# A change to a kernel

A Trainium2 kernel in raw Bass. Each change is traced through the code before it is run; then its result is given, and at the end why.

## The inputs

From the reference program:

~~~python
D_MODEL = 2048
BATCH = 1
SEQ = 256
DEPTH = 1
CHUNK = 64
Q_BLOCK = 128
HEAD_DIM = 128
D_MIX = D_MODEL
D_SB = D_MIX // 2
D_CH = D_MIX - D_SB
N_HEADS_SB = D_SB // HEAD_DIM
N_HEADS_CH = D_CH // HEAD_DIM
LEFT_CHUNKS = 8
BAND = LEFT_CHUNKS + 1
REL_CLIP = 256
N_REL = REL_CLIP + CHUNK
D_IN = 4 * D_SB + 4 * D_CH
NORM_EPS = 1e-6
NEG_BIG = -1e30
MLA_NOPE = 128
MLA_ROPE = 64
MLA_V = 128
MLA_HEADS = D_MODEL // MLA_V
MLA_Q_RANK = 768
MLA_KV_RANK = 512
MLA_QK = MLA_NOPE + MLA_ROPE
ROPE_THETA = 10000.0
SWA_HEAD_DIM = 64
SWA_HEADS = D_MODEL // SWA_HEAD_DIM
SWA_KV_HEADS = 4
SWA_GROUP = SWA_HEADS // SWA_KV_HEADS
WINDOW = 128
BLOCK = 128
REL_BUCKETS = 32
REL_MAX_DIST = 128
D_FF = 5632
CONV_WIDTH = 3
EPS = 1e-6
NEG = -1e30
MLA_IN = MLA_Q_RANK + MLA_KV_RANK + MLA_ROPE
SWA_Q = SWA_HEADS * SWA_HEAD_DIM
SWA_KV = SWA_KV_HEADS * SWA_HEAD_DIM
N_BRANCH = 2
IN_COLS = MLA_IN + SWA_Q + 2 * SWA_KV + N_BRANCH * D_MODEL
_drawn_inputs = setup_inputs
def setup_inputs(seed=0):
    out = dict(first_inputs(seed))
    for name, value in second_inputs(seed + 1).items():
        if name != "x":
            out[name + "_2"] = value
    return out
def setup_inputs(seed=0):
    import zlib
    import numpy as np
    out = dict(_drawn_inputs(seed))
    spreads = {}
    factors = {'norm_g': 6.122,
     'q_norm_g': 8.0,
     'k_norm_g': 8.0,
     'rel_bias': 8.0,
     'g_q_lat_2': 50.392,
     'g_kv_lat_2': 23.096,
     'sinks_2': 56.128,
     'conv_b_2': 200.0,
     'c_2': 3.509,
     'w_ada_2': 3.298,
     'b_ada_2': 8.0,
     'g_pre_mix_2': 8.0,
     'g_post_mix_2': 8.0,
     'w_in_2': 4.818,
     'w_uq_2': 5.144,
     'w_ukv_2': 4.839,
     'rel_bias_2': 44.38,
     'w_o_2': 4.82,
     'g_pre_ffn_2': 8.0,
     'g_post_ffn_2': 8.0,
     'w_up_2': 4.689,
     'conv_w_2': 4.679,
     'w_down_2': 4.686}
    for name, (base, spread) in spreads.items():
        noise = np.random.default_rng([zlib.crc32(name.encode()), seed]).standard_normal(out[name].shape)
        drawn = base * np.exp(spread * noise) if base else spread * noise
        out[name] = __import__('jax').numpy.asarray(drawn.astype(out[name].dtype))
    for name, factor in factors.items():
        out[name] = (out[name] * factor).astype(out[name].dtype)
    return out
~~~

## The kernel

This version passes the check below. Parts that the changes do not touch are left out, as marked.

~~~python
from contextlib import ExitStack, contextmanager
import numpy as np
import concourse.bass as bass
from concourse import mybir
F32 = mybir.dt.float32
F32R = mybir.dt.float32r
BF16 = mybir.dt.bfloat16
ALU = mybir.AluOpType
ACT = mybir.ActivationFunctionType
AX = mybir.AxisListType
ds = bass.ds
P = 128
SEQ = 256
ST = SEQ // P
D = 2048
KT = D // P
PANEL = 512
SLOTS = KT // 2
AHEAD = 3
RING = 4
# ... lines 21 to 24 left out
CHUNK = 64
REL_CLIP = 256
N_REL = REL_CLIP + CHUNK
MLA_H, ROPE, Q_RANK, KV_RANK = 16, 64, 768, 512
QT, VT = Q_RANK // P, KV_RANK // P
LAT = Q_RANK + KV_RANK + ROPE
# ... lines 31 to 39 left out
SH1, SC1, GT1, SH2, SC2, GT2 = range(6)
class Tally:
    def __init__(self, eng, credits):
        self.eng, self.credits = eng, credits
# ... lines 44 to 47 left out
        if self.i is not None and key in self.stride:
# ... lines 49 to 52 left out
    def ready(self, sem, k=1):
        return self._next(("ready", sem.name), k) + self.credits.get(sem.name, 0)
# ... lines 55 to 59 left out
    def loop(self, n, **strides):
        keys = {}
        for name, k in strides.items():
            what, sem = name.split("_", 1)
            keys[(what, sem)] = k
        before = dict(self.count)
        with self.eng.Fori(0, n) as i:
            self.i, self.stride = i, keys
            yield i
            self.i = None
        for key in {*self.count, *keys}:
            moved = self.count.get(key, 0) - before.get(key, 0)
            if moved != keys.get(key, 0):
                raise ValueError(f"{key}: moved {moved}, stride {keys.get(key, 0)}")
            self.count[key] = before.get(key, 0) + n * moved
def block_kernel(nc, x, norm_g, w_in, q_norm_g, k_norm_g, rel_bias, w_out, c_2, w_ada_2, b_ada_2,
# ... lines 76 to 79 left out
    with ctx:
# ... lines 81 to 83 left out
        credits = {"chunk_used": RING, "acc_free0": 1, "acc_free1": 1,
# ... lines 85 to 100 left out
        ada_raw = sb("ada_raw", [P, 2, 1024])
        arena = sb("arena", [P, 19584])
# ... lines 103 to 107 left out
        ADA_1 = arena[:, 12288:12288 + 2 * D]
        ADA_SC2 = arena[:, 16384:16384 + D]
        PARAM = arena[:, 16384:16384 + 768].rearrange("p (t n) -> p t n", t=6)
        QN_T = arena[:, 0:MLA_H * SEQ]
        QR = rows(4096, MLA_H * ROPE)
        KN_T = arena[:, 6144:6144 + MLA_H * SEQ]
        V = rows(10240, MLA_H * HD)
        LATR = rows(6144, LAT)
# ... lines 116 to 118 left out
        X_SQ = arena[:, 6144:6144 + 1024]
        MIX = rows(4096, D)
        G_MIX = arena[:, 8192:8192 + D]
        G_FFN = arena[:, 4096:4096 + D]
        H_FFN = rows(6144, D)
        YT = arena[:, 6144:6144 + FT * SEQ].rearrange("p (f t) -> p f t", f=FT)
# ... lines 125 to 131 stand in the diff
        s_sb = sb("s_sb", [P, 2, 384])
        pT = sb("pT", [P, 2, 384])
        bias = sb("bias", [P, 1024])
# ... lines 135 to 148 left out
        silu_c = sb("silu_c", [P, KT])
# ... lines 150 to 157 left out
        GATES = (rows(18432, PANEL), rows(12288, PANEL))
# ... lines 159 to 166 left out
        B_UP1 = 4
# ... lines 168 to 187 left out
        acc_free = [sem("acc_free0"), sem("acc_free1")]
# ... lines 189 to 191 left out
        ada_done = sem("ada_done")
# ... lines 193 to 206 left out
        x2_ready = sem("x2_ready")
# ... lines 208 to 227 left out
        acc_zeroed, row_landed, ffn_row_landed = sem("acc_zeroed"), sem("row_landed"), sem("ffn_row_landed")
# ... lines 229 to 235 left out
        def give(eng, *names):
            for name in names:
                eng.nop().then_inc(semaphores[name], credits[name])
# ... lines 239 to 252 left out
        DVE_PANEL = dict(ready_hi_ready=8)
# ... lines 254 to 260 left out
        X_PIECES = ((0, 256), (256, 512), (512, 1024), (1024, 1536), (1536, D))
# ... lines 262 to 264 left out
        B_ROT = 4
        B_SPREAD = 4
        def due(slot, after, start, before):
            j, odd = divmod(slot - after, 2)
            who = start if j >= 0 else before
            return None if odd or who is None else (*who, j % 4)
        FINAL_ORDER = ((0, 0), (0, 1), (0, 2), (0, 3), (1, 0), (1, 2), (1, 1), (1, 3))
        BY_PE = ((1, 2), (1, 3))
        N_PANELS = 16 + 4 + 3 + 1 + 4 + 4 + 4 + 4
        UQ, N_UQ, N_UKV = 4 * (HD + ROPE), 4 * QT, 4 * VT
        @block.sync
        def _(sp):
            T = Tally(sp, credits)
            n_raw, n_ada, n_bias = [0], [0], [0]
            def load(src, first=False):
                m = n_raw[0]
                n_raw[0] += 1
                if not first:
# ... lines 283 to 292 left out
            def load_ada(row, c0):
                j = n_ada[0] % 2
                n_ada[0] += 1
                sp.wait_ge(ada_done, T.free(ada_done))
                sp.dma_start(ada_raw[:, j, :], w_ada_2[0, ds(row, P), ds(c0, 1024)]).then_inc(ada_landed[j], 16)
            def panel(w, c0, following, beside=None, width=PANEL, block=lambda j: j):
                for slot in range(SLOTS):
                    if slot + RING < SLOTS:
                        load_chunk(w, block(slot + RING), c0, width=width)
                    else:
                        following(slot + RING - SLOTS)
                    if beside is not None:
                        beside(slot)
            def panels(n, w, c0, following, beside=None, block=lambda j: j, **strides):
                strides = dict(ready_lo_ready=8, **strides)
                if n > 1:
                    with T.loop(n - 1, **strides) as i:
                        panel(w, i * PANEL + c0, lambda j: load_chunk(w, block(j), i * PANEL + (c0 + PANEL)),
                              None if beside is None else lambda slot: beside(i, slot), block=block)
                last = c0 + PANEL * (n - 1)
                panel(w, last, following, None if beside is None else lambda slot: beside(n - 1, slot), block=block)
            def upto(w, c0, block=lambda j: j):
                return lambda j: load_chunk(w, block(j), c0)
            def turned(j):
                return (j + SLOTS // 2) % SLOTS
            W_IN, W_OUT, W_IN2, W_O = w_in[0], w_out[0], w_in_2[0], w_o_2[0]
# ... lines 319 to 323 left out
            def g1_ada(kt0):
                def beside(i, slot):
                    if slot % 2 == 0:
                        load_ada(i * P + kt0 * P, (SH1, SC1)[slot // 4] * D + 1024 * (slot // 2 % 2))
                return beside
            def chunk_bias(h):
# ... lines 330 to 332 left out
                for q0 in (0, CHUNK):
                    first, end = 2 * P * b + CHUNK - q0, 2 * P * (b + 1)
                    src = bass.AP(rel_bias.tensor, h * N_REL, [[1, CHUNK], [1, end - first]])
                    sp.dma_start(bias[q0:q0 + CHUNK, first:end], src).then_inc(bias_landed[b], 16)
# ... lines 337 to 349 left out
            def ada_piece(part, kt0, last=None):
                def beside(i, slot):
                    if last is not None and i is last:
                        slot = {5: 6, 6: 7}.get(slot, slot)
                    if slot % 2 == 0:
                        load_ada(i * (2 * P) + (kt0 + slot // 4) * P, part * D + 1024 * (slot // 2 % 2))
                return beside
            panels(4, W_OUT, 0, upto(W_IN2, 0), ada_piece(SC2, 0, 3), block=turned, free_ada_done=4)
            C_KVS = LAT + SWA_H * SWA_D
            sc2 = ada_piece(SC2, 8)
            panel(W_IN2, 0, upto(W_IN2, PANEL), lambda slot: sc2(0, slot))
            panel(W_IN2, PANEL, lambda j: load_chunk(W_IN2, j, 2 * PANEL, width=LAT - 2 * PANEL), lambda slot: sc2(1, slot))
            panel(W_IN2, 2 * PANEL, upto(W_IN2, C_KVS), lambda slot: sc2(2, slot), LAT - 2 * PANEL)
            def load_uq(j):
                load(w_uq_2[0, P * (j % QT):P * (j % QT + 1), UQ * (j // QT):UQ * (j // QT + 1)])
            def load_ukv(j):
                load(w_ukv_2[0, P * (j % VT):P * (j % VT + 1), 1024 * (j // VT):1024 * (j // VT + 1)])
# ... lines 367 to 380 stand in the diff
                src = w_up_2[0, 4 * P * (j // 2):4 * P * (j // 2 + 1), ds(c0 + (j % 2) * FF, 2 * P)]
# ... lines 382 to 388 stand in the diff
                        load_up(slot + RING, p * 256)
                    elif last:
                        load_down(slot // 2 - 2, slot % 2)
                    else:
                        load_up(slot + RING - SLOTS, p * 256 + 256)
                    if kt is not None and slot in (1, 5):
                        load_ada(kt * P, GT2 * D + 1024 * (slot // 4))
            up_panel(0)
            with T.loop(KT, ready_lo_ready=8, free_ada_done=2) as i:
                up_panel(i + 1, i)
            with T.loop(4, ready_lo_ready=8) as i:
                up_panel(i + (KT + 1))
            up_panel(21, last=True)
            with T.loop(FT // 2 - 2, ready_lo_ready=4) as i:
                for j in range(2):
                    for half in range(2):
                        load_down(i * 2 + (2 + j), half)
# ... lines 406 to 408 left out
            for k, (s, b) in enumerate(FINAL_ORDER):
                cols = slice(PANEL * b, PANEL * (b + 1))
                if (s, b) in BY_PE:
                    sp.wait_ge(fin_act, BY_PE.index((s, b)) + 1)
                else:
                    sp.wait_ge(fin_ready, sum(p not in BY_PE for p in FINAL_ORDER[:k + 1]))
# ... lines 415 to 417 left out
        def _(pool):
# ... lines 419 to 437 left out
            nc.gpsimd.memset(ADA_1, 0.0).then_inc(acc_zeroed, 1)
# ... lines 439 to 449 left out
            nc.gpsimd.memset(ADA_SC2, 0.0).then_inc(acc_zeroed, 1)
# ... lines 451 to 457 left out
            pool.wait_ge(acc_free[1], credits["acc_free1"] + 9)
            pool.wait_ge(qk_transposed, credits["qk_transposed"] + N_B)
# ... lines 460 to 465 left out
            pool.wait_ge(s_read, credits["s_read"] + N_B)
# ... lines 467 to 470 left out
            def rope(dst, src, heads, done):
# ... lines 472 to 480 left out
                nc.gpsimd.tensor_tensor(dst[:, :, 0:w], dst[:, :, 0:w], tmp_r[:, :, 0:w], ALU.add).then_inc(done, 1)
            T.skip(pool_step, 15)
            pool.wait_ge(mod_ready, 2)
            nc.gpsimd.memset(ADA_SH2[0], 0.0).then_inc(acc_zeroed, 1)
# ... lines 485 to 492 left out
            pool.wait_ge(acc_free[1], credits["acc_free1"] + 16 + 4 + 3)
            pool.wait_ge(mask_ready, 2)
            pool.wait_ge(acc_zeroed, 3)
# ... lines 496 to 511 left out
            pool.wait_ge(o_ready, credits["o_ready"] + N_B + MLA_H // 2)
            nc.gpsimd.memset(ADA_GT1, 0.0).then_inc(acc_zeroed, 1)
# ... lines 514 to 521 left out
            pool.wait_ge(acc_free[1], credits["acc_free1"] + 16 + 4 + 4 + 1)
# ... lines 523 to 531 left out
            pool.wait_ge(s_read, credits["s_read"] + N_B + MLA_H)
            for n in range(SWA_H // 2):
                if n:
                    stage_swa(n // 4, n % 4)
                else:
                    window_bias(0)
# ... lines 538 to 544 stand in the diff
            nc.gpsimd.dma_start(B_MIX, bass.AP(b_ada_2.tensor, GT1 * D, [[0, P], [1, D]])).then_inc(row_landed, 16)
            for s in range(ST):
# ... lines 547 to 553 stand in the diff
        @block.scalar
        def _(act):
            T = Tally(act, credits)
            n = [0]
            def split(width=PANEL):
                m = n[0]
                n[0] += 1
                act.wait_ge(landed[m % RING], T.ready(landed[m % RING], 16))
                act.wait_ge(chunk_used, T.free(chunk_used))
                nc.scalar.activation(part_of(w_hi, m, width), part_of(raw, m, width), ACT.Copy).then_inc(hi_ready, 1)
# ... lines 564 to 567 left out
            def square(src, total, scratch=None):
                width = src.shape[-1]
                dst = s_sb[:, :, :].rearrange("p a b -> p (a b)")[:, 0:width] if scratch is None else scratch[:, 0:width]
# ... lines 571 to 589 left out
            def scaled_unit(u, units, before, gain, shift, banks):
                j, tiles = units[u]
                act.wait_ge(rows_T, T.ready(rows_T))
                if u > 1:
                    act.wait_ge(aT_ready, before + u - 1)
# ... lines 595 to 643 left out
            def squares_b(p):
                for s in range(ST):
                    act.wait_ge(acc_free[s], T.ready(acc_free[s]))
                    for j in range(PANEL // HD):
                        nc.scalar.activation(full[:, 0:HD], QKV_B[:, s, ds(p * PANEL + j * HD, HD)], ACT.Square,
                                             accum_out=mean_b[:, s, ds(p * (PANEL // HD) + j, 1)]).then_inc(act_step, 1)
# ... lines 650 to 679 left out
            def copy_out(dst, chunks=SLOTS, row_scale=None):
                for s in range(ST):
                    products(s, chunks)
                    d = dst(s)
                    nc.scalar.activation(d, PS[:, s, 0:d.shape[-1]], ACT.Copy,
                                         scale=row_scale(s) if row_scale else 1.0).then_inc(acc_free[s], 1)
# ... lines 686 to 688 left out
            def gate(func, gates=GATES[1], row_scale=None):
                act.wait_ge(gates_used, T.free(gates_used))
                for s in range(ST):
                    products(s)
                    nc.scalar.activation(gates[:, s, :], PS[:, s, :], func,
                                         scale=row_scale(s) if row_scale else 1.0).then_inc(acc_free[s], 1)
            SP_ = ACT_PANEL
            norm = (lambda k: col[:, C_NORM + k:C_NORM + k + 1], lambda k: zero_c[:])
            def x_square(s, half):
                for j in range(3 + 2 * half):
                    act.wait_ge(x_landed[j], 16)
                nc.scalar.activation(X_SQ, X[:, s, 1024 * half:1024 * (half + 1)], ACT.Square,
                                     accum_out=squares[:, 2 * s + half:2 * s + half + 1]).then_inc(act_step, 1)
# ... lines 702 to 704 left out
            nc.scalar.activation(silu_c[:], col[:, C_C:C_C + KT], ACT.Exp, scale=-1.0).then_inc(silu_ready, 1)
# ... lines 706 to 770 left out
            def panel(start=None, before=None, func=None, gates=GATES[1], ahead=0, more=0):
                for slot in range(SLOTS):
                    if slot >= ahead:
                        split()
                    if func is not None and slot == (SLOTS - 1 if start else SLOTS - 2):
                        table_for(func)
                    if slot == SLOTS - 1 and func is not None:
                        gate(func, gates, inv_x if func == ACT.Silu else None)
                        for _ in range(more):
                            split()
                        if func == ACT.Silu:
                            nc.scalar.preload_act_table_set("natural_log_exp_and_others")
                    heads(slot, start, before)
# ... lines 784 to 807 left out
            def x1_squares(p):
                for s in range(ST):
                    act.wait_ge(acc_free[s], T.ready(acc_free[s]))
# ... lines 811 to 819 left out
            def last_x1_square(s):
                act.wait_ge(acc_free[s], T.ready(acc_free[s]))
# ... lines 822 to 846 left out
            for slot in range(SLOTS):
                if slot == SLOTS - 1:
                    for s in range(ST):
                        products(s)
                        nc.scalar.activation(KR[:, s, :], PS[:, s, LAT - 2 * PANEL - ROPE:LAT - 2 * PANEL], ACT.Copy)
                        nc.scalar.activation(LATR[:, s, 2 * PANEL:LAT], PS[:, s, 0:LAT - 2 * PANEL], ACT.Copy)\
                            .then_inc(acc_free[s], 1)
# ... lines 854 to 861 left out
            for e in range(2):
                part = slice(ROPE * e, ROPE * (e + 1))
# ... lines 864 to 866 left out
            for g in range(4):
                for k in range(QT):
# ... lines 869 to 877 left out
                    if g == 0 and k < 4:
                        part, s = divmod(k, ST)
                        act.wait_ge(acc_free[s], 1 + 16 + 4 + 3)
# ... lines 881 to 898 left out
            HEADS4 = dict(ready_qk_transposed=4, free_scores_done=4, ready_nm_full=4, ready_p_transposed=4,
# ... lines 900 to 918 left out
            def gained_squares(p, rows=range(ST)):
                for s in rows:
                    act.wait_ge(acc_free[s], 1 + N_PANELS - 4 + p + 1)
# ... lines 922 to 1012 left out
            act.wait_ge(y_done, credits["y_done"] + FT)
# ... lines 1014 to 1038 left out
        def _(dve):
            T = Tally(dve, credits)
            n = [0]
            def split(width=PANEL):
                m = n[0]
                n[0] += 1
                dve.wait_ge(hi_ready, T.ready(hi_ready))
                nc.vector.tensor_tensor(part_of(w_lo, m, width), part_of(raw, m, width),
                                        part_of(w_hi, m, width).bitcast(F32), ALU.subtract).then_inc(lo_ready, 1)
# ... lines 1048 to 1057 left out
            def gated(s, squares=False):
                if squares:
                    dve.wait_ge(gate_ready, T.ready(gate_ready))
                else:
                    dve.wait_ge(acc_free[s], T.ready(acc_free[s]))
# ... lines 1063 to 1066 left out
            def copy_out(dst, chunks=SLOTS):
                for s in range(ST):
                    products(s, chunks)
                    d = dst(s)
                    nc.vector.tensor_copy(d, PS[:, s, 0:d.shape[-1]]).then_inc(acc_free[s], 1)
            def scaled_out(dst):
                for s in range(ST):
                    products(s)
                    nc.vector.tensor_scalar(dst(s), PS[:, s, :], stat[:, 8 + s:9 + s], None, ALU.mult)\
                        .then_inc(acc_free[s], 1)
            def gate_out(p):
                for s in range(ST):
                    gated(s)
# ... lines 1080 to 1093 stand in the diff
                dve.wait_ge(ada_cols, T.ready(ada_cols))
                columns = PS[:, B_MOD, :].rearrange("p (k n) -> p k n", k=KT)[:, :, 0]
                nc.vector.tensor_tensor(mod[:, part, :], columns, mod[:, part, :], ALU.add)\
                    .then_inc(mod_ready, 1)
                T.skip(mod_ready)
            def mod_sums(part, bank):
                dve.wait_ge(ada_cols, T.ready(ada_cols))
                total = tmp_b[:, 0, :]
                link(nc.vector.tensor_reduce(total, PS[:, bank:bank + 4, :].rearrange("p b (k n) -> p (b k) n", k=4),
                                             AX.X, ALU.add))
                nc.vector.tensor_tensor(mod[:, part, :], total, col[:, C_ADA + KT * part:C_ADA + KT * (part + 1)],
                                        ALU.add).then_inc(mod_ready, 1)
                T.skip(mod_ready)
            def gain(j, g, part):
                dve.wait_ge(mod_ready, T.ready(mod_ready, 0))
                nc.vector.scalar_tensor_tensor(out=gains[:, j, :], in0=mod[:, part, :], scalar=1.0,
                                               in1=col[:, g:g + KT], op0=ALU.add, op1=ALU.mult).then_inc(mod_ready, 1)
# ... lines 1111 to 1125 left out
            def row_mean(at, first, parts):
# ... lines 1127 to 1129 left out
                nc.vector.tensor_scalar(v, v, 1.0 / D, EPS, ALU.mult, ALU.add).then_inc(std_ready, 1)
# ... lines 1131 to 1180 left out
            def softmax(kind, scale, i=None, j=None):
# ... lines 1182 to 1210 left out
                if kind == "swa":
                    nc.vector.scalar_tensor_tensor(
                        out=smx[:, 4:8].rearrange("p (t e) -> p t e", t=ST), in0=top, scalar=-1.0,
                        in1=minus_sink[:, :, ds(i * 8 + 2 * j, 2)], op0=ALU.mult, op1=ALU.min).then_inc(nm_full, 1)
# ... lines 1215 to 1252 left out
            ADA = dict(ready_ada_landed0=32, ready_ada_landed1=32, ready_ada_done=4)
            DP = dict(**DVE_PANEL, ready_acc_ready=1, ready_chunk_used=8)
# ... lines 1255 to 1263 left out
            def ada_piece(acc, p, slot, kt0):
                if slot % 2 == 0:
                    ada(acc, slot // 2 % 2, p * 2 + (kt0 + slot // 4))
# ... lines 1267 to 1283 left out
            dve.wait_ge(acc_zeroed, 1)
# ... lines 1285 to 1310 left out
            nc.vector.tensor_scalar(v, v, 1.0 / HD, EPS, ALU.mult, ALU.add).then_inc(mean_b_ready, 1)
# ... lines 1312 to 1361 left out
            dve.wait_ge(gates_used, credits["gates_used"] + 4)
            nc.vector.nop().then_inc(rows_ready, 2)
            OUTP = dict(**DP, **ADA)
            dve.wait_ge(acc_zeroed, 2)
            def add_out(c0, bank=0, rows=range(ST)):
                dve.wait_ge(x_again, 32)
                for s in rows:
                    products(s)
                    nc.vector.tensor_tensor(X[:, s, ds(c0, PANEL)], X[:, s, ds(c0, PANEL)], PS[:, bank + s, :],
                                            ALU.add).then_inc(acc_free[s], 1)
# ... lines 1372 to 1407 left out
            ada_piece(ADA_SC2, 0, 0, 8)
            rest_of_first_panel(lambda slot: ada_piece(ADA_SC2, 0, slot, 8))
            for p in (1, 2):
                for slot in range(SLOTS):
                    split(lat_width(p * SLOTS + AHEAD + slot))
                    ada_piece(ADA_SC2, p, slot, 8)
            for slot in range(SLOTS):
                split(lat_width(3 * SLOTS + AHEAD + slot))
                if slot % 2 == 0:
                    ada_piece(ADA_SC2, 3, slot, 8)
                if 1 <= slot <= 5:
                    columns_lo(slot - 1, latT_lo, latT_hi, lambda k: col[:, C_QLAT + k:C_QLAT + k + 1])
            T.skip(acc_ready, 4)
            T.skip(chunk_used, 4 * SLOTS)
# ... lines 1422 to 1428 stand in the diff
                if j == 4:
                    inverse_rms(2, 2 * ST)
                    link(nc.vector.tensor_scalar(stat[:, 10:12], stat[:, 10:12], float((HD + ROPE) ** -0.5), None, ALU.mult))
# ... lines 1432 to 1437 left out
                if j == 7:
                    mod_sums(SC2, B_UP1)
# ... lines 1440 to 1442 left out
                    nc.vector.tensor_copy(kv_inv, PS[:, 3, 0:SEQ]).then_inc(kv_inv_ready, 1)
            T.skip(chunk_used, N_UQ + N_UKV)
            dve.wait_ge(kv_inv_ready, 1)
# ... lines 1446 to 1453 stand in the diff
                                at = 1024 * g + PANEL * a + SEQ * e
                                last = nc.vector.tensor_tensor(KN_T[:, at:at + SEQ], PS[:, a, SEQ * e:SEQ * (e + 1)], kv_inv,
                                                               ALU.mult)
# ... lines 1457 to 1464 stand in the diff
            HEADS4 = dict(ready_scores_done=4, free_p_transposed=4, ready_s_read=4, ready_p_done=4, ready_o_ready=4)
            def panel(p, start, before, out, acc=None):
                for slot in range(SLOTS):
# ... lines 1468 to 1473 stand in the diff
                if acc is not None:
                    out(p)
# ... lines 1476 to 1482 stand in the diff
            def gate_mla(p):
                for s in range(ST):
                    gated(s)
# ... lines 1486 to 1488 left out
            for s in range(ST):
                T.skip(acc_free[s], 4 + 4 + 4)
            dve.wait_ge(acc_zeroed, 4)
            panel(0, ("swa", 0), ("mla", 3), gate_mla, ADA_GT1)
            with T.loop(3, **OUTP, **HEADS4, ready_win_landed0=32, ready_win_landed1=32, ready_bias_used=4,
                        ready_acc_free0=1, ready_acc_free1=1, ready_dve_step=8) as i:
                panel(i + 1, ("swa", i + 1), ("swa", i), gate_mla, ADA_GT1)
            dve.wait_ge(acc_zeroed, 4)
            def gate_swa(p):
                for s in range(ST):
                    gated(s)
                    o = QS[:, s, ds(p * PANEL, PANEL)]
                    link(nc.vector.tensor_tensor(o, o, GATES[1][:, s, :], ALU.mult))
                    o = o.rearrange("p (h n) -> p h n", h=4)
                    last = nc.vector.tensor_tensor(o, o, QO(s, p), ALU.add)
                last.then_inc(gates_used, 1)
            def gates_panel(p, before=None, last=False):
                for slot in range(SLOTS):
                    split()
                    ada_piece(ADA_GT1, p, slot, 8)
                    heads(slot, None, before)
# ... lines 1510 to 1512 left out
            gates_panel(0, ("swa", 3))
            with T.loop(2, **OUTP, ready_acc_free0=1, ready_acc_free1=1, ready_dve_step=2) as i:
                gates_panel(i + 1)
            gates_panel(3, last=True)
# ... lines 1517 to 1523 stand in the diff
                    dve.wait_ge(spread_done, half + 1)
                    dve.wait_ge(row_landed, 32)
                    nc.vector.tensor_tensor(B_MIX[:, cols], PS[:, B_SPREAD:B_SPREAD + 2, :].rearrange("p b n -> p (b n)"),
                                            B_MIX[:, cols], ALU.add).then_inc(g_read, 1)
                    dve.wait_ge(g_read, half + 1)
                    link(nc.vector.tensor_tensor(G_MIX[:, cols], B_MIX[:, cols], G_MIX[:, cols], ALU.mult))
            def o_out(i, rows=range(ST)):
                cols = slice(PANEL * i, PANEL * (i + 1))
                for s in rows:
                    gated(s, squares=True)
                    nc.vector.tensor_tensor(MIX[:, s, cols], PS[:, 2 * ((i + 1) % 2) + s, :], G_MIX[:, cols],
                                            ALU.mult).then_inc(acc_free[s], 1)
            def dots(p, rows=range(ST)):
                cols = slice(PANEL * p, PANEL * (p + 1))
                for s in rows:
                    dve.wait_ge(acc_free[s], 1 + N_PANELS - 4 + p + 1)
# ... lines 1540 to 1560 stand in the diff
                    nc.vector.scalar_tensor_tensor(out=X[:, s, cols], in0=MIX[:, s, cols], scalar=stat[:, 8 + s:9 + s],
                                                   in1=X[:, s, cols], op0=ALU.mult, op1=ALU.add).then_inc(x2_ready, 1)
            def mean_of_sum(s):
                dve.wait_ge(var_ready, T.ready(var_ready))
                inv, v = stat[:, 8 + s:9 + s], stat[:, 2 + s:3 + s]
                cross_sum, square_sum, part = smx[:, 4:5], smx[:, 5:6], smx[:, 6:7]
                nc.vector.tensor_scalar(part, inv, 1.0 / D, None, ALU.mult)
                link(nc.vector.tensor_reduce(smx[:, 4:6], sums[:, 8 * s:8 * s + 8].rearrange("p (q j) -> p q j", q=2),
                                             AX.X, ALU.add))
                link(nc.vector.scalar_tensor_tensor(out=part, in0=square_sum, scalar=part, in1=cross_sum,
                                                    op0=ALU.mult, op1=ALU.add))
                nc.vector.scalar_tensor_tensor(out=v, in0=part, scalar=inv, in1=stat[:, 6 + s:7 + s],
                                               op0=ALU.mult, op1=ALU.add).then_inc(std_ready, 1)
            row_mean(0, 0, 4)
            o_out(3, [0])
# ... lines 1576 to 1585 stand in the diff
            dots(3, [1])
            inverse_rms(1, 1)
            mean_of_sum(1)
            residual(1, 0)
            mod_columns(SH2)
            inverse_rms(3, 1)
            diagonal(1, 3)
            residual(1, 1)
# ... lines 1594 to 1596 left out
            residual(1, 2)
            split()
            split_unit(2, GROUPS)
            residual(1, 3)
# ... lines 1601 to 1665 left out
            dve.wait_ge(y_done, credits["y_done"] + FT)
# ... lines 1667 to 1690 left out
            def mean_square(s):
# ... lines 1692 to 1694 left out
                nc.vector.tensor_scalar(v, v, 1.0 / D, EPS, ALU.mult, ALU.add).then_inc(std_ready, 1)
            def final(s, b):
                cols = slice(PANEL * b, PANEL * (b + 1))
                nc.vector.scalar_tensor_tensor(out=X[:, s, cols], in0=H_FFN[:, s, cols], scalar=stat[:, 8 + s:9 + s],
                                               in1=X[:, s, cols], op0=ALU.mult, op1=ALU.add).then_inc(fin_ready, 1)
# ... lines 1700 to 1719 left out
        def _(pe):
# ... lines 1721 to 1729 left out
            def chunk(slot, kts, a_hi=None, a_lo=None, width=PANEL, k0=0, bank=0, wait=True):
# ... lines 1731 to 1736 left out
                for s in range(ST):
                    if slot == 0 and wait:
                        pe.wait_ge(acc_free[s], T.free(acc_free[s]))
# ... lines 1740 to 1765 left out
            def keep_busy(n, bank):
                for _ in range(n):
                    pe.transpose(PS[:, bank, 0:P], ident[:], ident[:])
# ... lines 1769 to 1904 left out
            def x_group(j):
                if j in (0, 1, 2, 4, 6):
                    pe.wait_ge(x_landed[(0, 1, 2, 4, 6).index(j)], 16)
# ... lines 1908 to 1948 left out
            pe.wait_ge(o_done, credits["o_done"] + N_B)
# ... lines 1950 to 1953 left out
            def panel(start=None, before=None, columns_read=None):
                for slot in range(SLOTS):
                    chunk(slot, KT)
                    if columns_read is not None and slot == 0:
                        pe.wait_ge(mod_ready, columns_read)
                    if h := due(slot, 4, start, before):
                        if h[0] == "sb":
                            sb_O(h[1] * 4 + h[2])
                        else:
                            head_O(h[0], values(*h), *((2, SWA_D) if h[0] == "swa" else ()))
                    if h := due(slot, 3, start, before):
                        sb_C(h[2] % 2) if h[0] == "sb" else head_P(h[0])
                    if h := due(slot, 1, start, before):
                        if h[0] == "mla":
                            mla_S(h[1], h[2])
                        else:
                            sb_Z(h[2] % 2) if h[0] == "sb" else head_S(h[0])
                    if h := due(slot, 0, start, before):
                        if h[0] == "sb":
                            sb_T()
                        elif h[0] == "swa" or h[2] % 2 == 0:
                            head_T(h[0], h[2])
# ... lines 1976 to 1983 left out
            pe.wait_ge(ada_done, credits["ada_done"] + 64)
# ... lines 1985 to 2000 left out
            for s in range(ST):
                pe.wait_ge(acc_free[s], T.free(acc_free[s]))
# ... lines 2003 to 2054 left out
            for g in range(4):
                for kt in range(QT):
                    m = n[0] % RING
                    n[0] += 1
                    first, last = kt == 0, kt == QT - 1
                    pe.wait_ge(lo_ready, T.ready(lo_ready))
                    for a in range(2):
                        if first:
                            pe.wait_ge(q_out, 3 * g + a - 2) if g else pe.wait_ge(acc_free[a], T.free(acc_free[a], 0) + 1)
# ... lines 2064 to 2066 left out
                    if first and g:
                        pe.wait_ge(q_out, 3 * g)
                    for s in range(ST):
                        mm = rows_of(PS[:, 2, SEQ * s:SEQ * (s + 1)], s, m, (HD + ROPE, HD), kt, first and s == 0, last)
                    mm.then_inc(chunk_used, 1)
                    if (g, kt) == (0, 1):
                        pe.wait_ge(kr_ready, 1)
                        pe.wait_ge(ada_done, credits["ada_done"] + 64 + 32)
                        ada_transpose(ADA_SC2, B_UP1)
# ... lines 2076 to 2080 left out
            pe.wait_ge(kv_inv_ready, 1)
            for g in range(4):
                for kt in range(VT):
# ... lines 2084 to 2090 stand in the diff
                    pe.wait_ge(lo_ready, T.ready(lo_ready))
                    for a in range(2):
                        if first:
                            pe.wait_ge(k_out, 2 * g + a - 1) if g else pe.wait_ge(q_out, 10 + a)
                        mm = columns_pair(a, m, [2 * HD * (2 * a + e) for e in range(2)], QT + kt, first, last)
                        if last:
                            mm.then_inc(k_acc, 1)
                    for s in range(ST):
                        if first:
                            pe.wait_ge(v_out, 2 * g + s - 1) if g else pe.wait_ge(q_out, 12)
                        mm = rows_of(PS[:, 2 + s, :], s, m, (2 * HD, HD), QT + kt, first, last)
# ... lines 2102 to 2104 left out
            HEADS4 = dict(ready_stage_full=4, free_qkT_full=4, ready_qkT_full=4, free_s_read=4,
# ... lines 2106 to 2108 left out
            panel(("mla", 0), columns_read=6)
            for i in range(3):
                panel(("mla", i + 1), ("mla", i))
            panel(("swa", 0), ("mla", 3))
            with T.loop(3, **PE_PANEL, **HEADS4) as i:
                panel(("swa", i + 1), ("swa", i))
            panel(None, ("swa", 3))
            with T.loop(2, **PE_PANEL) as i:
                panel()
            def gated_rows(s, k):
                return QS[:, s, P * k:P * (k + 1)]
            turning_panel(gated_rows, credits["gates_used"] + 4 + 4 + 3)
            def o_step(slot, columns):
                chunk(slot, KT, bank=2, wait=False)
                if slot == 2:
# ... lines 2124 to 2130 stand in the diff
            turned_panel(gated_rows, o_step)
            for p in range(1, 3):
                for slot in range(SLOTS):
# ... lines 2134 to 2137 left out
            pe.wait_ge(ada_done, credits["ada_done"] + 64 + 96)
            pe.wait_ge(acc_free[1], 1 + N_PANELS - 1)
            ada_reduce(ADA_SH2[1])
            def up_views(m):
                return [t[:, m, :].rearrange("p (k n) -> p k n", k=4) for t in (w_hi, w_lo)]
            def up_chunk(slot, odd, columns=None):
# ... lines 2144 to 2147 left out
                bank = (B_UP1 if odd else 0) + 2 * (slot % 2)
# ... lines 2149 to 2158 left out
                for k in range(4):
                    if columns is not None and k % 2 == 0:
                        columns(2 * (slot // 2) + k // 2)
                    for e in range(2):
                        wide(e, k)
# ... lines 2164 to 2182 stand in the diff
                    for s in range(ST):
                        mm = scaled_rows(SKEW + slot, s, B_UP1)
                    mm.then_inc(rows_T, 1)
            with T.loop(10, ready_lo_ready=16, free_conv_sum=4) as i:
# ... lines 2187 to 2189 left out
            for slot in range(SLOTS):
                up_chunk(slot, True)
                if slot == 4:
                    pe.wait_ge(ada_done, credits["ada_done"] + 64 + 96 + 32)
                    pe.wait_ge(conv_sum, credits["conv_sum"] + FT - 2)
                    spread(ADA_GT2, 0, range(4))
            def down(j, at, s, half, first, last, used=False):
# ... lines 2197 to 2209 left out
            for s in range(ST):
                if s == 1:
                    pe.wait_ge(conv_sum, credits["conv_sum"] + FT + 2)
# ... lines 2213 to 2280 left out
~~~

## The check

Each version is built for the chip and then run in the instruction-level simulator with its race detector on. The run must end, and the outputs must be finite and agree with the reference within bounds. A version can fail by a data race, a semaphore race, a deadlock, NaN or inf, wrong values, a read of memory that it has not written, or a refusal by the build. The simulator fills memory that was never written with NaN and refuses most reads of bytes that still belong to an earlier tile. The race detector takes semaphore waits and drains, with what follows from them, as order. Queue order serves between TensorE's matmuls and transposes, except in the row-tile case below; on another engine it does not order a compute instruction's write after an earlier compute instruction's read, whatever the distance. It also counts as data races, when nothing orders them, two engines on one PSUM bank and 32-partition quadrant, reads included; two matmuls from different row tiles of one tiling mode into one bank and quadrant; and two Pool instructions in which different Q7 cores both read or both write the same 16 partitions, the cores being counted from each operand's start partition. A wait on an engine's compute instruction covers its earlier compute instructions. Most reads of SBUF or PSUM bytes last written under another tensor's name are refused, padding included.

## Change 1, to the kernel above

~~~diff
--- before.py
+++ after.py
@@ -125,7 +125,7 @@
         JUNK = arena[:, 10240:10240 + 8 * PANEL].rearrange("p (b n) -> p b n", b=8)
         B_MIX = arena[:, 4096:4096 + D]
         ADA_GT1 = arena[:, 6144:6144 + D]
-        ADA_SH2 = [arena[:, at:at + D] for at in (14336, 10240)]
+        ADA_SH2 = [arena[:, 14336:14336 + D], arena[:, 10240:10240+D]]
         ADA_GT2 = arena[:, 17408:17408 + D]
         stage = sb("stage", [P, ST, 2, HD])
         qkT = sb("qkT", [P, 2 * SEQ])
@@ -367,14 +367,14 @@
             panels(1, W_IN2, C_KVS, load_uq, lambda i, slot: ada_piece(SC2, 14)(i, slot))
             for j in range(N_UQ):
                 load_uq(j + RING) if j + RING < N_UQ else load_ukv(j + RING - N_UQ)
-                if j % 2 == 0 and j < KT:
+                if j % 2 == 0:
                     load_ada(j // 4 * P, SH2 * D + 1024 * (j // 2 % 2))
             for j in range(N_UKV):
                 load_ukv(j + RING) if j + RING < N_UKV else load_chunk(W_IN2, j + RING - N_UKV, LAT)
-                if j % 2 == 0:
-                    load_ada((8 + j // 2) // 2 * P, SH2 * D + 1024 * (j // 2 % 2))
+                if j in (0, 2, 4, 6):
+                    load_ada((12 + j // 2) // 2 * P, SH2 * D + 1024 * (j // 2 % 2))
             C_G = C_KVS + 2 * SWA_G * SWA_D
-            panels(4, W_IN2, LAT, upto(W_IN2, C_G))
+            panels(4, W_IN2, LAT, upto(W_IN2, C_G), ada_piece(SH2, 8), free_ada_done=4)
             panels(4, W_IN2, C_G, upto(W_IN2, C_G + D), ada_piece(GT1, 0), free_ada_done=4)
             panels(4, W_IN2, C_G + D, upto(W_O, 0), ada_piece(GT1, 8), free_ada_done=4)
             def load_up(j, c0):
@@ -382,7 +382,7 @@
                 load(src.rearrange("(k p) n -> p k n", p=P))
             def load_down(kt, half):
                 load(w_down_2[0, ds(kt * P, P), 1024 * half:1024 * (half + 1)])
-            panels(4, W_O, 0, lambda j: load_up(j, 0), ada_piece(SH2, 8, 3), free_ada_done=4)
+            panels(4, W_O, 0, lambda j: load_up(j, 0))
             def up_panel(p, kt=None, last=False):
                 for slot in range(SLOTS):
                     if slot + RING < SLOTS:
@@ -538,7 +538,6 @@
                 if n < SWA_H // 2 - 1:
                     window_bias(n + 1)
             pool.wait_ge(o_ready, credits["o_ready"] + N_B + MLA_H)
-            nc.gpsimd.memset(ADA_SH2[1], 0.0).then_inc(acc_zeroed, 1)
             nc.gpsimd.dma_start(G_MIX, bass.AP(g_post_mix_2.tensor, 0, [[0, P], [1, D]])).then_inc(row_landed, 16)
             pool.wait_ge(x_saved, 32)
             pool.wait_ge(gates_used, credits["gates_used"] + 4 + 4 + 4)
@@ -547,7 +546,7 @@
                 nc.gpsimd.dma_start(X[:, s, :], x1_dram[s * P:(s + 1) * P, :]).then_inc(x_again, 16)
             pool.wait_ge(rows_T, T_SEAM_4)
             nc.gpsimd.memset(ADA_GT2, 0.0).then_inc(acc_zeroed, 1)
-            pool.wait_ge(acc_zeroed, 6)
+            pool.wait_ge(acc_zeroed, 5)
             nc.gpsimd.dma_start(ADA_GT2[0:1, :], b_ada_2[:, GT2 * D:(GT2 + 1) * D]).then_inc(ffn_row_landed, 16)
             pool.wait_ge(rows_ready, 8)
             nc.gpsimd.dma_start(G_FFN, bass.AP(g_post_ffn_2.tensor, 0, [[0, P], [1, D]])).then_inc(ffn_row_landed, 16)
@@ -1080,14 +1079,18 @@
                     dst = (QKV_B if p < 2 else QKV_A)[:, s, ds(p % 2 * PANEL, PANEL)]
                     last = nc.vector.tensor_tensor(dst, dst, GATES[0][:, s, :], ALU.mult)
                 last.then_inc(gates_used, 1)
-            def ada(acc, half, kt):
+            def ada(acc, half, kt, first=False):
                 j = n_ada[0] % 2
                 n_ada[0] += 1
                 dve.wait_ge(ada_landed[j], T.ready(ada_landed[j], 16))
                 part = acc[:, 1024 * half:1024 * (half + 1)]
                 dve.wait_ge(ada_done, T.ready(ada_done, 0))
-                nc.vector.scalar_tensor_tensor(out=part, in0=ada_raw[:, j, :], scalar=silu_c[:, ds(kt, 1)],
-                                               in1=part, op0=ALU.mult, op1=ALU.add).then_inc(ada_done, 1)
+                if first:
+                    nc.vector.tensor_scalar(part, ada_raw[:, j, :], silu_c[:, ds(kt, 1)], None, ALU.mult)\
+                        .then_inc(ada_done, 1)
+                else:
+                    nc.vector.scalar_tensor_tensor(out=part, in0=ada_raw[:, j, :], scalar=silu_c[:, ds(kt, 1)],
+                                                   in1=part, op0=ALU.mult, op1=ALU.add).then_inc(ada_done, 1)
                 T.skip(ada_done)
             n_ada = [0]
             def mod_columns(part):
@@ -1422,7 +1425,7 @@
             dve.wait_ge(acc_zeroed, 3)
             for j in range(N_UQ):
                 split(lat_width(4 * SLOTS + AHEAD + j))
-                if j % 2 == 0 and j < KT:
+                if j % 2 == 0:
                     ada(ADA_SH2[0], j // 2 % 2, j // 4)
                 if j == 3:
                     mean(2, [Q_RANK, KV_RANK])
@@ -1446,8 +1449,6 @@
             for g in range(4):
                 for k in range(VT):
                     if k == VT - 1:
-                        if g == 3:
-                            mod_sums(SH2, B_UP1)
                         for a in range(2):
                             dve.wait_ge(k_acc, 2 * g + a + 1)
                             for e in range(2):
@@ -1457,8 +1458,10 @@
                             last.then_inc(k_out, 1)
                     split()
                     j = VT * g + k
-                    if j % 2 == 0:
-                        ada(ADA_SH2[0], j // 2 % 2, (8 + j // 2) // 2)
+                    if j in (0, 2, 4, 6):
+                        ada(ADA_SH2[0], j // 2 % 2, (12 + j // 2) // 2)
+                    if j == 9:
+                        mod_sums(SH2, B_UP1)
             for t in range(ST):
                 nc.vector.tensor_scalar(minus_sink[:, t, :], sink[:], -1.0, None, ALU.mult)
             dve.wait_ge(mask_ready, 2)
@@ -1468,6 +1471,8 @@
                     split()
                     if acc is not None:
                         ada_piece(acc, p, slot, 0)
+                    elif slot % 2 == 0:
+                        ada(ADA_SH2[1], slot // 2 % 2, p * 2 + (8 + slot // 4), before is None and slot < 4)
                     elif slot == SLOTS - 1:
                         out(p)
                     heads(slot, start, before)
@@ -1476,7 +1481,7 @@
             def qs_out(p):
                 copy_out(lambda s: QS[:, s, ds(p * PANEL, PANEL)])
             panel(0, ("mla", 0), None, qs_out)
-            with T.loop(3, **DP, **HEADS4, ready_dve_step=8) as i:
+            with T.loop(3, **OUTP, **HEADS4, ready_dve_step=8) as i:
                 panel(i + 1, ("mla", i + 1), ("mla", i), qs_out)
             def QO(s, p):
                 return QN_T[:, ds(p * (4 * SEQ), 4 * SEQ)].rearrange("p (h s n) -> p h s n", h=4, s=ST)[:, :, s, :]
@@ -1517,7 +1522,6 @@
             dve.wait_ge(gates_used, credits["gates_used"] + 4 + 4 + 4)
             nc.vector.nop().then_inc(rows_ready, 2)
             def o_slot(slot):
-                ada_piece(ADA_SH2[1], 0, slot, 8)
                 if slot in (3, 6):
                     half = slot // 6
                     cols = slice(1024 * half, 1024 * (half + 1))
@@ -1540,21 +1544,17 @@
                     link(nc.vector.scalar_tensor_tensor(out=DOT, in0=MIX[:, s, cols], scalar=2.0 / D, in1=X[:, s, cols],
                                                         op0=ALU.mult, op1=ALU.mult,
                                                         accum_out=sums[:, 8 * s + p:8 * s + p + 1]))
-            dve.wait_ge(acc_zeroed, 5)
             turned_panel(o_slot, lambda: o_out(0))
             dve.wait_ge(x_again, 64)
             dots(0)
             for p in range(1, 3):
                 for slot in range(SLOTS - 1):
                     split()
-                    ada_piece(ADA_SH2[1], p, slot, 8)
                 o_out(p)
                 split()
                 dots(p)
             for slot in range(SLOTS - AHEAD):
                 split()
-                ada_piece(ADA_SH2[1], 3, slot, 8)
-            ada_piece(ADA_SH2[1], 3, 6, 8)
             def residual(s, *quarters):
                 for q in quarters:
                     cols = slice(PANEL * q, PANEL * (q + 1))
@@ -1576,10 +1576,11 @@
             dots(3, [0])
             inverse_rms(0, 1)
             mean_of_sum(0)
-            residual(0, 0, 1)
-            split()
+            residual(0, 0)
             inverse_rms(2, 1)
             diagonal(0, 2)
+            residual(0, 1)
+            split()
             residual(0, 2, 3)
             row_mean(1, 4, 4)
             o_out(3, [1])
@@ -2084,7 +2085,7 @@
                     m = n[0] % RING
                     n[0] += 1
                     first, last = kt == 0, kt == VT - 1
-                    if last and g == 3:
+                    if first and g == 2:
                         pe.wait_ge(mod_ready, 4)
                         pe.wait_ge(ada_done, credits["ada_done"] + 64 + 32 + 16)
                         ada_transpose(ADA_SH2[0], B_UP1)
@@ -2124,7 +2125,7 @@
                     columns(EARLY)
                 if slot in (2, 5):
                     if slot == 2:
-                        pe.wait_ge(ada_done, credits["ada_done"] + 64 + 32 + 16 + 32)
+                        pe.wait_ge(ada_done, credits["ada_done"] + 64 + 96)
                     else:
                         pe.wait_ge(g_read, 1)
                     spread(ADA_GT1, B_SPREAD, (0, 1) if slot == 2 else (2, 3))
@@ -2164,19 +2165,20 @@
                     for e in range(2):
                         mm = narrow(e, k)
                 mm.then_inc(chunk_used, 1)
-            pe.wait_ge(acc_free[0], 1 + N_PANELS)
-            pe.wait_ge(acc_free[1], 1 + N_PANELS)
             pe.wait_ge(rows_ready, T.ready(rows_ready))
-            pe.wait_ge(x2_ready, 2)
             for j in range(SKEW):
+                pe.wait_ge(x2_ready, 1 + j // 2)
                 scaled_rows(j, 0, B_UP1)
-            keep_busy(6, 2)
+            keep_busy(10, 2)
             pe.wait_ge(rows_ready, T.ready(rows_ready))
             for j in range(SKEW):
                 pe.wait_ge(x2_ready, 5 + j // 2)
                 scaled_rows(j, 1, B_UP1).then_inc(rows_T, 1)
             base = T.ready(aT_ready, len(GROUPS)) - len(GROUPS)
             for slot in range(SLOTS):
+                if slot == 0:
+                    pe.wait_ge(acc_free[0], 1 + N_PANELS)
+                    pe.wait_ge(acc_free[1], 1 + N_PANELS)
                 up_chunk(slot, False, lambda j: pe.wait_ge(aT_ready, base + j + 1))
                 if slot < SKEW:
                     pe.wait_ge(x2_ready, 7 + slot // 2)
~~~

### Trace

1. The hunks, in order.
   - ADA_SH2 is rewritten as an explicit list: arena words 14336..16384 and 10240..12288, the same addresses as before.
   - Sync: the SH2 loads run over all 24 UQ chunks plus four UKV chunks. The second half (kt 8..15) moves from the W_O panels to the W_IN2/LAT panels.
   - W_O panels lose their `beside`.
   - Pool: the memset of `ADA_SH2[1]` goes, and the acc_zeroed wait falls from 6 to 5.
   - DVE `ada` gains `first`, which writes with a plain multiply.
   - DVE UQ/UKV loops follow the new loads, and `mod_sums(SH2, B_UP1)` moves to j == 9.
   - DVE `panel` accumulates `ADA_SH2[1]` when `acc` is None, and the loop uses OUTP.
   - `o_slot` and the W_O panels lose ada work, and `dve.wait_ge(acc_zeroed, 5)` goes.
   - residual/diagonal/split are reordered.
   - PE: `ada_transpose(ADA_SH2[0])` moves to g == 2, the ada_done wait becomes 64+96, the acc_free waits move into the slot loop, the x2_ready waits become finer, and keep_busy goes to 10.

2. Do loads and consumers pair up? UQ has N_UQ = 4*6 = 24 chunks. Even j gives 12 loads, kt = j//4 = 0..5, with half alternating 0,1. UKV j = 0,2,4,6 gives (12+j//2)//2 = 6,6,7,7, halves 0,1,0,1. That is 16 pieces for kt 0..7, and both sides use the same expressions. In the LAT panels sync loads row i*256 + (8+slot//4)*128 and DVE uses kt = p*2 + 8 + slot//4. At p=0 slot 0 that is 8, at p=3 slot 6 it is 15. The pairing is exact.

3. Do the ada_done totals agree? 64, then SC2 32, SH2[0] 16, SH2[1] 16 and GT1 32 make 160 = 64+96 for the GT1 spread. The later wait before `ada_reduce(ADA_SH2[1])` is also 64+96. `ADA_SH2[0]` waits 64+32+16 = 112, reached after j = 6, before the PE's j = 8. The loop stride `ready_ada_done=4` fits four pieces a trip. Landed strides of 32 are two pieces per buffer. These close.

4. Can mod_sums at j == 9 deadlock? The PE transposes at j = 8 before its own lo_ready wait, needing ada_done 112 and mod_ready 4 only. DVE has issued both by j = 6. DVE at j = 9 then waits for ada_cols, which the PE gives without needing DVE's later work. No cycle on the printed lines.

5. Is `tensor_scalar(part, ada_raw, silu_c[:, ds(kt,1)], None, ALU.mult)` legal and complete? It is an SBUF input with a [P,1] fp32 scalar, all starting at partition 0. `before is None and slot < 4` is true only at p=0, slots 0 and 2, halves 0 and 1, so both 1024-word halves are initialised once. In the loop `before` is a tuple. No unwritten read follows, so the lost memset itself is covered.

6. The lost memset also carried a wait: `pool.wait_ge(o_ready, credits["o_ready"] + N_B + MLA_H)`, that is, after all 16 MLA heads. What did it protect? `V = rows(10240, MLA_H * HD)`. The body of `rows` is left out, but QR = rows(4096, 1024) is followed by KN_T at 6144, which fits two sequence tiles of the given width. So V is 2 * 2048 words, 10240..14336, ending where ADA_SH2[0] starts. Its s = 0 tile is 10240..12288, exactly ADA_SH2[1]. KN_T supports this reading: ADA_GT1 at 6144..8192 is KN_T's first eight heads, and its memset waits for MLA_H // 2.

7. Is V still live when the new writes run? They run in `panel(0, ("mla", 0), None, qs_out)` and the three loop trips ("mla", i+1). The PE in those same panels calls `head_O(h[0], values(*h), ...)` for MLA heads. `values` is left out, but V is the MLA values buffer and the only one named so; KN_T and QN_T hold keys and queries. So V is needed through the drain of ("mla", 3) in the first SWA panel.

8. Panel 0 by hand. DVE slot 0: split, then `ada` writes words 10240..11264, heads 0..7 of V, s = 0. Slot 2 writes 11264..12288, heads 8..15. The PE's first head_O comes at slot 4: due(4, 4) gives j = 0, head 0. Its chunk 4 waits for that chunk's split, which DVE, `AHEAD` = 3 chunks in front, makes in its slot 1, and DVE's slot-4 ada, half 0, comes after it. So the PE reads head 0 (words 10240..10368) while DVE rewrites 10240..11264. Does anything order them? The ada waits are `ada_landed[j]` (a DMA) and `ada_done` (DVE's own); neither follows the PE's read. In the other direction, the lo_ready for slot 4 is raised before the ada, so it does not cover it. `heads(4)` comes after the ada in DVE's loop and cannot hold it back. An earlier DVE wait on the PE can cover only what the PE issued before its slot-4 head_O.

9. Could softmax progress serialise them? head_O needs probabilities from DVE's earlier heads steps, which are before the slot-4 ada at most; that orders neither access after the other. A middle trip repeats it: in panel 1 slot 0, due(0, 4) gives j = -2, head 2 of ("mla", 0), after chunk 0, beside DVE's half-0 write after split 0. In the last trip the same holds for later groups. Engines are independent processors ordered only by semaphores, as the Trainium skill's architecture page states.

10. Even where an order happens to hold, slot 0 has already replaced V's s = 0 rows of heads 0..7 by ada products before any head is multiplied, and slot 2 those of heads 8..15 before those heads are. So the MLA outputs would be wrong too, and finite. The addresses are in one tensor, `arena`, so no refusal by tensor name comes first.

11. The remaining places, briefly. x2_ready `1 + j // 2` follows residual(0,0) then (0,1); residual(0,0) precedes diagonal, so no cycle there. `keep_busy(10, 2)` writes bank 2 before the moved acc_free waits; o_out(3) reads banks 0 and 1, and bank 2 was read by o_out(2), which DVE issued before the diagonal whose rows_ready the PE awaits. acc_zeroed now has five increments (ADA_1, SC2, SH2[0], GT1, GT2), and the Pool's wait for 5 is met. Any DVE wait for 6 in left-out lines cannot be judged.

12. Weighing: the moved accumulation sits on live V while its only guard, the o_ready wait, was removed with the memset. The unordered DVE write against the PE read is met in the first MLA panel; wrong values would show only at the end. The forecast is a data race on arena words 10240..12288.

Verdict before the run: it fails with a data race (chance of passing: 4 in 100).

### Result

The version failed with a data race.

~~~text
RaceCondition: Single-core race (core 0)
WRITE(arena) without proper synchronization with prior op READ(arena) which is PE instruction #3517, but this WRITE is only synchronized with PE instructions through #3503.
Prior Instruction I-11124 :  PE Matmult out=[dt.float32@PS_set+3712:[[4096, 128], [1, 128]]] in=[dt.float32@arena_set+10240:[[19584, 128], [1, 128]], dt.float32@pT_set+128:[[768, 128], [1, 128]]] start_tensor_calc=True stop_tensor_calc=False tile_size=(128, 128) tile_position=(0, 0) 
Current Instruction I-5936 : DVE TensorScalarPtr wait:S[ada_done]>=116 out=[dt.float32@arena_set+10240:[[19584, 128], [1, 1024]]] in=[dt.float32@ada_raw_set:[[2048, 128], [1, 1024]], dt.float32@silu_c_set+9:[[16, 128], [1, 1]], dt.float32@arena_set+10240:[[19584, 128], [1, 1024]]] op0=AluOpType.mult reverse0=False op1=AluOpType.add reverse1=False apply_transpose=False is_tensor_scalar_addr=False is_scalar_tensor_tensor=True is_tensor_tensor_scan=False negate_second_output=False  update:S[ada_done]++1
~~~

## Trying a fix

Steps 6 to 8 found it. `arena_set+10240` is `V`: PE #3517 (I-11124) reads 128 words, while DVE I-5936 accumulates 1024 there, ordered only behind PE #3503. The second accumulator needs dead storage; `ADA_SH2[0]`'s words qualify on the printed lines, `mod_sums` having waited for its transposes.

~~~diff
--- before.py
+++ after.py
@@ -126,5 +126,5 @@
         B_MIX = arena[:, 4096:4096 + D]
         ADA_GT1 = arena[:, 6144:6144 + D]
-        ADA_SH2 = [arena[:, 14336:14336 + D], arena[:, 10240:10240+D]]
+        ADA_SH2 = [arena[:, 14336:14336 + D], arena[:, 14336:14336 + D]]
         ADA_GT2 = arena[:, 17408:17408 + D]
         stage = sb("stage", [P, ST, 2, HD])
~~~

V ends at word 14336, so the new sums leave it alone. `mod_sums(SH2, B_UP1)` waits for `ada_cols` before the plain multiplies overwrite the first half's accumulator, and both 1024-word halves start afresh. `YT` reaches these words only in the later up phase. The main risk is a left-out buffer that takes words 14336 to 16384 during the attention panels; a left-out wait for six `acc_zeroed` increments would deadlock. Chance of passing: 66 in 100.

The patched version failed with a data race.

~~~text
RaceCondition: Single-core race (core 0)
WRITE(arena) without proper synchronization with prior op WRITE(arena) which is DVE instruction #741, but this WRITE is only synchronized with DVE instructions through #739.
Prior Instruction I-6163 : DVE TensorScalarPtr wait:S[ada_done]>=R[DVE_tmp_6160] out=[dt.float32@arena_set+15360:[[19584, 128], [1, 1024]]] in=[dt.float32@ada_raw_set+1024:[[2048, 128], [1, 1024]], dt.float32@silu_c_set:R[DVE_tmp_6116][[16, 128], [1, 1]], dt.float32@arena_set+15360:[[19584, 128], [1, 1024]]] op0=AluOpType.mult reverse0=False op1=AluOpType.add reverse1=False apply_transpose=False is_tensor_scalar_addr=False is_scalar_tensor_tensor=True is_tensor_tensor_scan=False negate_second_output=False  update:S[ada_done]++1
[cut]
~~~

### A second try, on top of the first

The `V` race is gone, but the first try's storage was not free. `I-6163`, DVE #741, adds into half 1, words 15360 to 16383, in an MLA loop trip; a later arena write is ordered only through DVE #739. The current instruction is cut. Very likely it is `qs_out`: `QS` has 2 * 2048 words, and 14336 to 18432 is the gap between `V` and `GATES[0]`; trip p = 2 would then write from 15360. With `QN_T`, `QR`, `KN_T` and `V` live, the MLA panels have no 2048 words left. The faulty choice is accumulating there. A repair that keeps the W_O panels free of loads takes a later place that is still before them: words 10240 to 12288, once `V` is dead. The odd slots of the four SWA gate panels hold sixteen pieces, which sync and DVE must take alternately with GT1's, with doubled strides.

~~~diff
--- before.py
+++ after.py
@@ -126,5 +126,5 @@
         B_MIX = arena[:, 4096:4096 + D]
         ADA_GT1 = arena[:, 6144:6144 + D]
-        ADA_SH2 = [arena[:, 14336:14336 + D], arena[:, 14336:14336 + D]]
+        ADA_SH2 = [arena[:, 14336:14336 + D], arena[:, 10240:10240 + D]]
         ADA_GT2 = arena[:, 17408:17408 + D]
         stage = sb("stage", [P, ST, 2, HD])
@@ -375,7 +375,8 @@
                     load_ada((12 + j // 2) // 2 * P, SH2 * D + 1024 * (j // 2 % 2))
             C_G = C_KVS + 2 * SWA_G * SWA_D
-            panels(4, W_IN2, LAT, upto(W_IN2, C_G), ada_piece(SH2, 8), free_ada_done=4)
+            panels(4, W_IN2, LAT, upto(W_IN2, C_G))
             panels(4, W_IN2, C_G, upto(W_IN2, C_G + D), ada_piece(GT1, 0), free_ada_done=4)
-            panels(4, W_IN2, C_G + D, upto(W_O, 0), ada_piece(GT1, 8), free_ada_done=4)
+            panels(4, W_IN2, C_G + D, upto(W_O, 0),
+                   lambda i, slot: ada_piece(SH2 if slot % 2 else GT1, 8)(i, slot - slot % 2), free_ada_done=8)
             def load_up(j, c0):
                 src = w_up_2[0, 4 * P * (j // 2):4 * P * (j // 2 + 1), ds(c0 + (j % 2) * FF, 2 * P)]
@@ -1472,6 +1473,4 @@
                     if acc is not None:
                         ada_piece(acc, p, slot, 0)
-                    elif slot % 2 == 0:
-                        ada(ADA_SH2[1], slot // 2 % 2, p * 2 + (8 + slot // 4), before is None and slot < 4)
                     elif slot == SLOTS - 1:
                         out(p)
@@ -1482,5 +1481,5 @@
                 copy_out(lambda s: QS[:, s, ds(p * PANEL, PANEL)])
             panel(0, ("mla", 0), None, qs_out)
-            with T.loop(3, **OUTP, **HEADS4, ready_dve_step=8) as i:
+            with T.loop(3, **DP, **HEADS4, ready_dve_step=8) as i:
                 panel(i + 1, ("mla", i + 1), ("mla", i), qs_out)
             def QO(s, p):
@@ -1512,4 +1511,6 @@
                     split()
                     ada_piece(ADA_GT1, p, slot, 8)
+                    if slot % 2:
+                        ada(ADA_SH2[1], slot // 2 % 2, p * 2 + (8 + slot // 4), before is not None and slot < 4)
                     heads(slot, None, before)
                     if last:
@@ -1517,5 +1518,6 @@
                 gate_swa(p)
             gates_panel(0, ("swa", 3))
-            with T.loop(2, **OUTP, ready_acc_free0=1, ready_acc_free1=1, ready_dve_step=2) as i:
+            GP = dict(DP, ready_ada_landed0=64, ready_ada_landed1=64, ready_ada_done=8)
+            with T.loop(2, **GP, ready_acc_free0=1, ready_acc_free1=1, ready_dve_step=2) as i:
                 gates_panel(i + 1)
             gates_panel(3, last=True)
~~~

`V` is last read in the first SWA panel, and DVE has waited for later PE work before it writes there. Slots 1 and 3 of the first gate panel start both halves afresh. Each trip has eight pieces, four per buffer, so strides 8 and 64 match. The total before `spread` remains 64 + 96, and W_O stays free of loads. Left-out gate-panel lines, or a hidden fault in the reordered PE tail, are the main risks. Chance of passing: 73 in 100.

The patched version passed the check.

The run confirms that the doubled strides close and that both races are gone. It does not confirm the placing of `QS`, inferred from left-out lines; the second try's "no 2048 words left" rests on the same placing. The patched version was not run on a chip. The patch cures the fault and gives up the accumulation beside the MLA panels. The first try's "qualify on the printed lines" was false: nothing printed shows words 14336 to 16384 free after `mod_sums`, and the run found a write there that is not ordered after the accumulator's.

## Why change 1 failed

The rule, from the check's text: a DVE write needs a semaphore path from an earlier PE read of the same bytes. The change moved the accumulator's writes into the MLA panels, ahead of the last reads of `V`, so no such path can cover them all. Before the change, the path ran from the `o_ready` wait for all MLA heads over the Pool memset to `dve.wait_ge(acc_zeroed, 5)`.

The first try's patch met a second rule: storage lent to an accumulator must be free of its next owner too, until the accumulator's last reader has finished. Being free of its previous owner is not enough, and a later write to the same bytes also needs a path from the accumulator's last write.

A chip would be harmed by the change as first made: slot 0 overwrites the first half of `V`'s first token tile before any head multiplies it (not run), and the Trainium skill's architecture page says that engines synchronise only by semaphores.

The trace in hindsight. Steps 6 to 8 decided it, and the first message bears out step 8's pair. Step 12 is false: "its only guard, the o_ready wait, was removed with the memset". `pool.wait_ge(o_ready, credits["o_ready"] + N_B + MLA_H)` still stands; what went is the memset's `acc_zeroed` increment and `dve.wait_ge(acc_zeroed, 5)`. Step 6's "The lost memset also carried a wait" leans the same way.

`V`'s extent and `values` rested on left-out lines; the first message settles that the PE multiplies words from arena+10240 with `pT`. Step 10's wrong values were not seen, since the race ended the run. The patched version lacks that overwrite, because its pieces follow the MLA heads. It keeps the plain first multiply, the missing memset, the moved PE waits and `mod_sums` at j == 9, and it passed with all of them in place.

To carry over. When an accumulation into a reused arena region is moved, whether or not its zeroing memset is dropped, list which buffers live at those words from the first new write to the accumulator's last read, and check that a semaphore path leads from the old buffer's last reader to that first write, and from the accumulator's last reader to the next owner's first write.
